# A change to a kernel

A Trainium2 kernel in raw Bass. Each change is traced through the code before it is run; then its result is given, and at the end why.

## The inputs

From the reference program:

~~~python
D_MODEL = 1024
BATCH = 1
SEQ = 256
DEPTH = 2
CHUNK = 64
HG_HEADS = 4
HG_DK = 128
HG_W = HG_HEADS * HG_DK
RET_HEADS = 4
RET_DK = 128
RET_DV = 256
RET_QK = RET_HEADS * RET_DK
RET_V = RET_HEADS * RET_DV
ML_HEADS = 4
ML_DK = 128
ML_DV = 256
ML_QK = ML_HEADS * ML_DK
ML_V = ML_HEADS * ML_DV
CONV_W = 4
D_FF = 4 * D_MODEL
EPS = 1e-6
GATE_CAP = 15.0
ROPE_BASE = 10000.0
N_EVEN = (DEPTH + 1) // 2
N_ODD = DEPTH // 2
EVEN_IN = 4 * HG_W + 2 * RET_QK + 2 * RET_V
EVEN_OUT = HG_W + RET_V
ODD_IN = 2 * ML_QK + 2 * ML_V + 2 * ML_HEADS
DEPTH_2 = 1
N_HEADS = 8
HEAD_DIM = 128
ATTN_WIDTH = N_HEADS * HEAD_DIM
CONV_WIDTH = 1024
CONV_K = 3
MOBA_BLOCK = 256
MOBA_TOPK = 3
Q_CHUNK = 8
N_BUCKETS = 32
MAX_DISTANCE = 128
IN_WIDTHS = (ATTN_WIDTH, ATTN_WIDTH, ATTN_WIDTH, ATTN_WIDTH,
             CONV_WIDTH, CONV_WIDTH, CONV_WIDTH, CONV_WIDTH,
             D_MODEL, D_MODEL)
IN_COLS = sum(IN_WIDTHS)
IN_OFFSETS = tuple(int(o) for o in np.cumsum(IN_WIDTHS)[:-1])
def setup_inputs(seed=0):
    out = dict(first_inputs(seed))
    for name, value in second_inputs(seed + 1).items():
        if name != "x":
            out[name + "_2"] = value
    return out
def setup_inputs(seed=0):
    import zlib
    import numpy as np
    out = dict(_drawn_inputs(seed))
    spreads = {}
    factors = {'hg_lower_bound': 2.934,
     'od_conv_b': 7.458,
     'norm_g_2': 8.0,
     'rel_bias_2': 64.0,
     'w_o_attn_2': 3.774}
    for name, (base, spread) in spreads.items():
        noise = np.random.default_rng([zlib.crc32(name.encode()), seed]).standard_normal(out[name].shape)
        drawn = base * np.exp(spread * noise) if base else spread * noise
        out[name] = __import__('jax').numpy.asarray(drawn.astype(out[name].dtype))
    for name, factor in factors.items():
        out[name] = (out[name] * factor).astype(out[name].dtype)
    return out
~~~

## The kernel

This version passes the check below. Parts that the changes do not touch are left out, as marked.

~~~python
from contextlib import ExitStack
import numpy as np
import concourse.bass as bass
from concourse import mybir
F32 = mybir.dt.float32
F32R = mybir.dt.float32r
U8 = mybir.dt.uint8
ALU = mybir.AluOpType
ACT = mybir.ActivationFunctionType
AX_X = mybir.AxisListType.X
P = 128
D = 1024
SEQ = 256
KT = D // P
TT = SEQ // P
CHUNK = 64
HEADS = 4
# ... lines 18 to 20 left out
ATT_HEADS = 8
# ... lines 22 to 25 left out
UCOLS = 256
UELEMS = KT * UCOLS
RING = 4
AHEAD = 3
# ... lines 30 to 34 left out
T_IDENT = 2176
T_ONEHOT = 2304
T_MASKS = 2560
T_END = 3584
# ... lines 39 to 44 left out
ROWS1 = 121
R2_C, R2_NORM, R2_BADA, R2_CONVW = 0, 8, 16, 40
ROWS2 = 64
def shape_tables():
    f32 = np.float32
    tbl = np.zeros((P, T_END), f32)
    half = P // 2
# ... lines 52 to 80 left out
QK_ORDER = (0, 2, 1, 3)
def weight_units():
    A, B = "A", "B"
    us = []
    def cols(w, c0, n, role):
# ... lines 86 to 125 left out
UNITS = weight_units()
NU = len(UNITS)
A_OF = {}
SPLIT_OF = {}
for _u, _it in enumerate(UNITS):
    if _it[0] == "A":
        A_OF[_u] = len(A_OF)
    if _it[0] != "C":
        SPLIT_OF[_u] = len(SPLIT_OF)
# ... lines 135 to 138 left out
EVAC = {"hf": "act", "hq": "act", "hi": "act", "rq": "dve", "rk": "dve", "rv": "act", "hgate": "act",
# ... lines 140 to 142 left out
FORM = {r: "F" for r in EVAC} | {"hi": "T", "rv": "T", "mv": "T", "av": "T", "mc": "T", "ma": "T"}
EVAC_UNITS = {e: [u for u in A_OF if EVAC[UNITS[u][3]] == e] for e in ("act", "dve")}
A_UNITS = list(A_OF)
PHASE = {f"out{p}": p for p in range(7)}
PHASE_KT = (12, 32, 8, 32, 8, 8, 8)
def at(role, i=0):
    return next(u for u, it in enumerate(UNITS) if it[3] == role and it[4] == i)
# ... lines 150 to 156 stand in the diff
def build(nc, a, out):
    ctx = ExitStack()
    with ctx:
        cursor = [(nc.sbuf_base + 63) // 64 * 64]
        def place(name, shape, dt, at_byte=None):
            size = int(np.prod(shape[1:])) * (1 if dt == U8 else 4)
            if at_byte is None:
                at_byte = cursor[0]
                cursor[0] += (size + 31) // 32 * 32
            return nc.alloc_sbuf_tensor_at(name, list(shape), dt, offset=at_byte)
        raw = place("raw", (P, RING, UELEMS), F32)
        wh = place("wh", (P, RING, UELEMS), F32R)
        wl = place("wl", (P, RING, UELEMS), F32R)
        x = place("x", (P, TT, D), F32)
        hh = place("hh", (P, KT, SEQ), F32R)
        hl = place("hl", (P, KT, SEQ), F32R)
        y_at = cursor[0]
        yh = place("yh", (P, 12, SEQ), F32R)
        yl = place("yl", (P, 12, SEQ), F32R)
# ... lines 176 to 186 stand in the diff
        wg = place("wg", (P, KT, 8), F32)
        mod = place("mod", (P, 24), F32)
        cf = place("cf", (P, KT), F32)
        ones = place("ones", (P, 1), F32)
        eps = place("eps", (P, 1), F32)
        sd = place("sd", (P, 16), F32)
        st = place("st", (P, 16), F32)
        rs = place("rs", (P, 16), F32)
        lb = place("lb", (P, 3, HEADS), F32)
        lbs = place("lbs", (P, 4, HEADS), F32)
# ... lines 197 to 206 left out
        gs = place("gs", (P, KT), F32)
        mx = place("mx", (P, 2, 2), F32)
        sm = place("sm", (P, 2, 2), F32)
        assert cursor[0] <= nc.sbuf_usable_end, (cursor[0], nc.sbuf_usable_end)
        PS = [ctx.enter_context(nc.psum_tensor(f"bank{i}", [P, 512], F32)) for i in range(8)]
        scratch_dram = nc.dram_tensor("bias_scratch", (ATT_HEADS, 384), F32, kind="Internal").ap()
# ... lines 213 to 226 stand in the diff
        block = ctx.enter_context(nc.Block())
        wf = work[:, :, :].rearrange("p k t -> p (k t)")
        ar = arena[:, :]
        def view(lo, *dims):
# ... lines 231 to 236 left out
        rows1, rows2 = ar[:, 10240:10368], ar[:, 10368:10496]
        rel_in, onehot = ar[0:32, 10496:10504], ar[0:32, 10512:10768]
        u_row = ar[0:ATT_HEADS, 10768:11152]
# ... lines 240 to 270 left out
        fin_t, fin_gain, fin_gate = view(0, TT, D), view(4096, D), view(5120, D)
        fin_p, fin_junk = view(6144, TT, D), view(8192, TT, D)
        yg, junk_x, junk_y, grow = view(0, TT, D), view(2048, TT, D), view(6144, 4, 512), view(8192, D)
# ... lines 274 to 278 left out
        PRENORM = {at("hf"): 0, at("up0"): 1, at("mv"): 2, at("up1"): 3, at("aq"): 4}
# ... lines 280 to 289 left out
        LATE = (1, 2, 3)
# ... lines 291 to 295 left out
        def acc(t, half):
# ... lines 297 to 299 left out
        def half_of(half):
            return slice(512 * half, 512 * (half + 1))
# ... lines 302 to 308 left out
        def wait_acc(eng, p, t, half):
            if (t, half) == (1, 1):
                wait_used(eng, last_of(f"out{p}"))
            else:
                eng.wait_ge(S["acc"], 3 * p + 2 * t + half + 1)
# ... lines 314 to 317 left out
        def wait_evac(eng, u):
            eng.wait_ge(S["evac_act"] if EVAC[UNITS[u][3]] == "act" else S["evac_dve"], evac_value(u))
        def wait_used(eng, u):
            eng.wait_ge(S["used"], u + 1)
        def split_by(u):
            return LOW_OF[u][0]
        def wait_low(eng, u):
            eng.wait_ge(S["lo_" + LOW_OF[u][0]], LOW_OF[u][1])
        def unit_src(u):
            kind, w, c0, _, _ = UNITS[u]
            src = a[w]
# ... lines 329 to 353 stand in the diff
                    eng.dma_start(wg[:, :, :],
                                  a["od_w_in"][:, 3072:3080].rearrange("(k p) c -> p k c", p=P)).then_inc(S["d_wg"], 16)
                    eng.dma_start(gzb[:, :], a["gate_b"].broadcast_to([P, 8])).then_inc(S["d_wg"], 16)
                if u == at("mv"):
                    eng.wait_ge(S["y_src"], 6)
                    eng.dma_start(tables[:, 0:384], a["tbl"][:, T_CAUSAL:T_CAUSAL + 384]).then_inc(S["d_causal"], 16)
                for n, (v, i) in enumerate((("up0", 3), ("up0", 8), ("up1", 3), ("up1", 8))):
                    if u == at(v, i):
                        if n % 2 == 0:
                            eng.wait_ge(S["yl_pool"], y_pairs_before(2, False) if n == 0 else y_pairs_before(4, False))
                        else:
                            eng.wait_ge(S["x_n"], 4 * n)
                        src = a["rows1"]
                        eng.dma_start(grow, bass.AP(tensor=src.tensor, offset=src.offset + P * (16 * n + 8),
                                                    ap=[[0, P], [1, D]])).then_inc(S["d_grow"], 16)
                if u == at("aq", 1):
                    eng.wait_ge(S["mod"], 12)
                    eng.dma_start(gate_dram.rearrange("o (k p) -> p (o k)", p=P), mod[:, 16:24],
                                  allow_slow_non_contiguous=True).then_inc(S["d_gate"], 16)
                if u == at("out5"):
                    eng.wait_ge(S["aout"], ATT_HEADS)
                    eng.wait_ge(S["d_gate"], 16)
                    eng.dma_start(fin_gate, gate_dram.broadcast_to([P, D])).then_inc(S["d_gain"], 16)
                    eng.dma_start(fin_gain, a["final_gain"].broadcast_to([P, D])).then_inc(S["d_gain"], 16)
                if u == at("aq"):
                    eng.wait_ge(S["warg"], HEADS)
                    eng.wait_ge(S["gbm"], 1)
                    eng.wait_ge(S["d_u"], 16)
                    src = scratch_dram
                    eng.dma_start(bias[:, :, :], bass.AP(tensor=src.tensor, offset=src.offset,
                                                         ap=[[1, P], [384, ATT_HEADS], [1, SEQ]])).then_inc(S["d_bias"], 16)
                if u >= RING:
# ... lines 386 to 418 stand in the diff
                for g in range(2):
                    if g == 1 and between is not None:
                        between()
                    for k in range(KT):
                        first, last = k == 0, k == KT - 1
                        c = slice(g * P, (g + 1) * P)
                        if FORM[role] == "F":
                            dst = o[:, g * SEQ:(g + 1) * SEQ]
                            mm(dst, w_hi[:, k, c], hh[:, k, :], first, False)
                            mm(dst, w_hi[:, k, c], hl[:, k, :], False, False)
                            m = mm(dst, w_lo[:, k, c], hh[:, k, :], False, last)
                        else:
                            dst = o[:, g * UCOLS:(g + 1) * UCOLS]
                            mm(dst, hh[:, k, c], w_hi[:, k, :], first, False)
                            mm(dst, hh[:, k, c], w_lo[:, k, :], False, False)
                            m = mm(dst, hl[:, k, c], w_hi[:, k, :], False, last)
                m.then_inc(S["used"], 1)
            def mod_sums(u):
                i = UNITS[u][4]
                part = mod_part(i)
                for g in range(2):
                    m = mm(PS[2][:, 8 + 2 * i + g:9 + 2 * i + g], part[:, g * P:(g + 1) * P], ones[:, :], True, True)
                m.then_inc(S["used"], 1)
            def b_part(u, t, half, first, last):
                role, i = UNITS[u][3:]
                w_hi, w_lo = slot(wh, u, "B"), slot(wl, u, "B")
                kt = 2 * i if PHASE[role] not in (1, 3) else 2 * (i % 4)
                for k in range(2):
                    y_hi, y_lo = yh[:, kt + k, t * P:(t + 1) * P], yl[:, kt + k, t * P:(t + 1) * P]
                    mm(acc(t, half)[:, :], y_hi, w_hi[:, k, half_of(half)], first and k == 0, False)
                    mm(acc(t, half)[:, :], y_hi, w_lo[:, k, half_of(half)], False, False)
                    m = mm(acc(t, half)[:, :], y_lo, w_hi[:, k, half_of(half)], False, last and k == 1)
                return m
            def b_forward(u):
                i = UNITS[u][4]
                end = u == last_of("out4")
                for t in range(TT):
                    for half in range(2):
                        m = b_part(u, t, half, i == 0, end)
                        if end and (t, half) != (1, 1):
                            m.then_inc(S["acc"], 1)
                m.then_inc(S["used"], 1)
# ... lines 461 to 466 stand in the diff
                        m = b_part(u, t, half, False, True)
                        m.then_inc(S["used"] if (t, half) == (1, 1) else S["acc"], 1)
            def merged_turn(t):
                for half in range(2):
                    eng.wait_ge(S["merged"], 2 * t + half + 1)
                    for j in range(4):
                        m = eng.transpose(m_bank(t, half)[:, j * P:(j + 1) * P],
                                          merged[:, t, 512 * half + j * P:512 * half + (j + 1) * P], ident[:, :])
                    m.then_inc(S["mturn"], 1)
# ... lines 476 to 496 stand in the diff
                return mm(dst, col.broadcast_to([P, P]), ident[:, :], True, True)
            def x_spread(n):
                eng.wait_ge(S["x_rs"], n)
                spread(PS[3][:, 0:P], rs[:, 0:1])
                spread(PS[3][:, P:2 * P], rs[:, 1:2]).then_inc(S["x_bc"], 1)
            def x_turn(n):
                for t in range(TT):
                    for k in range(KT):
                        if n in LATE:
                            if k % 4 == 0:
                                eng.wait_ge(S["x_n"], 4 * (n - 1) + 2 * t + k // 4 + 1)
                        elif k == 0:
                            eng.wait_ge(S["x_w"], (2 if n == 4 else 0) + t + 1)
                        src = x if n in LATE else work_t
# ... lines 511 to 521 stand in the diff
                dst = PS[2 + i % 2]
                if i >= 2:
                    eng.wait_ge(S["pred"], i - 1)
                if lv != 7:
# ... lines 526 to 541 left out
            def gated_out():
                eng.wait_ge(S["pred"], len(items))
                for h in range(HEADS):
                    dst = PS[2 + h // 2][:, (h % 2) * SEQ:(h % 2 + 1) * SEQ]
# ... lines 546 to 623 left out
            def ml_spread():
# ... lines 625 to 627 left out
            def att_scores(h):
                if h == 0:
                    wait_evac(eng, last_of("ak"))
                if h >= 2:
                    eng.wait_ge(S["lg"], h - 1)
# ... lines 633 to 635 left out
            def att_turn(h):
                eng.wait_ge(S["p"], h + 1)
                if h >= 2:
                    eng.wait_ge(S["pt"], h - 1)
# ... lines 640 to 643 left out
            def att_out(h):
                eng.wait_ge(S["pt"], h + 1)
                if h >= 2:
                    eng.wait_ge(S["aout_v"], h - 1)
                pt, o = wf[:, 768 + 384 * (h % 2):768 + 384 * (h % 2 + 1)], PS[6 + h % 2]
                mm(o[:, 0:SEQ], a_v[:, 0, h * P:(h + 1) * P], pt[:, 0:SEQ], True, False)
                mm(o[:, P:2 * P], a_v[:, 1, h * P:(h + 1) * P], pt[:, SEQ:SEQ + P], False, True).then_inc(S["aout"], 1)
            for u in range(NU):
                kind, _, _, role, i = UNITS[u]
                if role in ("up0", "mv", "up1", "aq") and i == 0:
                    x_turn(1 + ("up0", "mv", "up1", "aq").index(role))
                if u == at("out6"):
                    b_last()
                if role == "out6":
                    continue
                if kind != "C":
# ... lines 660 to 674 stand in the diff
                    p = PHASE[role]
                    if p in (1, 3):
                        eng.wait_ge(S["yl_dve"], (p // 2) * 16 + i + 1)
                    else:
                        eng.wait_ge(S["yl_pool"], y_pairs_before(p, False) + i + 1)
                    if i == 0 and p == 4:
                        eng.wait_ge(S["aout_v"], ATT_HEADS)
# ... lines 682 to 691 left out
                if u == at("rgate"):
                    wait_evac(eng, last_of("rv"))
# ... lines 694 to 734 left out
        def _(eng):
            steps = [0]
            def link(ins):
                steps[0] += 1
                ins.then_inc(S["step_dve"], 1)
                eng.wait_ge(S["step_dve"], steps[0])
            def tt(o, x, y, op):
                return eng.tensor_tensor(o, x, y, op)
            def ts(o, x, c1, c2, op0, op1=ALU.bypass):
                return eng.tensor_scalar(o, x, c1, c2, op0, op1)
            def stt(o, x, c, y, op0, op1):
                return eng.scalar_tensor_tensor(out=o, in0=x, scalar=c, in1=y, op0=op0, op1=op1)
# ... lines 747 to 755 stand in the diff
                wait_used(eng, u - RING)
                eng.wait_ge(S["c_act"], 1)
                w, o = slot(raw, u, "C"), mod_part(UNITS[u][4])
                link(ts(o, w[:, 0, :], cf[:, 0:1], None, ALU.mult))
                for k in range(1, KT - 1):
                    link(stt(o, w[:, k, :], cf[:, k:k + 1], o, ALU.mult, ALU.add))
                stt(o, w[:, KT - 1, :], cf[:, KT - 1:KT], o, ALU.mult, ALU.add).then_inc(S["lo_ada"], 1)
# ... lines 763 to 767 left out
            def x_root(n):
                eng.wait_ge(S["x_sd"], n + 2)
                eng.reciprocal(rs[:, 0:2], sd[:, 0:2]).then_inc(S["x_rs"], 1)
            def prenorm(n):
                if n in (0, 4):
                    for t in range(TT):
# ... lines 774 to 779 stand in the diff
                        if k % 2 == 0:
                            eng.wait_ge(S["hh"], KT * n + k + 2)
                        ts(h_shift[:, k, :], x_bank(n, k), gain(n, k), mod[:, k:k + 1], ALU.mult, ALU.add).then_inc(S["hpart"], 1)
                        eng.wait_ge(S["hpart"], k + 1)
                        tt(hl[:, k, :], h_shift[:, k, :], hh[:, k, :].bitcast(F32), ALU.subtract).then_inc(S["hl"], 1)
                    else:
                        if k % 2 == 0:
                            eng.wait_ge(S["hh"], KT * n + k + 2)
                        stt(hl[:, k, :], x_bank(n, k), gain(n, k), hh[:, k, :].bitcast(F32), ALU.mult,
                            ALU.subtract).then_inc(S["hl"], 1)
# ... lines 790 to 792 left out
            def postnorm(n):
                eng.wait_ge(S["d_grow"], 16 * (n + 1))
                for t in range(TT):
                    for half in range(2):
                        eng.wait_ge(S["ysq"], 4 * n + 2 * t + half + 1)
                        m = tt(yg[:, t, half_of(half)], acc(t, half)[:, :], grow[:, half_of(half)], ALU.mult)
                    eng.wait_ge(S["ysd"], 2 * n + t + 1)
                    link(m)
                    link(eng.reciprocal(rs[:, 2 + t:3 + t], sd[:, 2 + t:3 + t]))
                    for half in range(2):
                        stt(x[:, t, half_of(half)], yg[:, t, half_of(half)], rs[:, 2 + t:3 + t], x[:, t, half_of(half)],
                            ALU.mult, ALU.add).then_inc(S["x_n"], 1)
# ... lines 805 to 821 stand in the diff
                dst = r_qk[:, 2 * i:2 * i + 2, which, :]
                tmp = scr2[:, 2 + i % 2, :].rearrange("p (h t) -> p h t", h=2)
                ps = bank(u)[:, :].rearrange("p (h t) -> p h t", h=2)
                half = P // 2
                def both(x):
                    return x.unsqueeze(1).broadcast_to([x.shape[0], 2, SEQ])
                if i == 0 and which == 0:
                    eng.wait_ge(S["d_tables"], 16)
                link(tt(dst, ps, both(cosT), ALU.mult))
                link(tt(tmp[0:half], ps[half:P], both(sinT[half:P]), ALU.mult))
                tt(tmp[half:P], ps[0:half], both(sinT[0:half]), ALU.mult).then_inc(S["evac_dve"], 1)
                eng.wait_ge(S["evac_dve"], evac_value(u))
                tt(dst, dst, tmp, ALU.add).then_inc(S["rope"], 1)
            def conv_taps(u):
                i = UNITS[u][4]
                pair = QK_ORDER[i]
                ps = m_raw[:, i % 2, :, :]
                tt(ps, bank(u)[:, :].rearrange("p (h t) -> p h t", h=2), x_rms(2), ALU.mult).then_inc(S["evac_dve"], 1)
# ... lines 840 to 969 left out
            def before(u):
# ... lines 971 to 1031 left out
                if u == at("mog", 3):
# ... lines 1033 to 1038 left out
                    tt(by_t, rs[:, 0:8].rearrange("p (h t) -> p t h", t=2), gden[:, :, :], ALU.mult).then_inc(S["mc"], 1)
# ... lines 1040 to 1052 left out
            for u in range(-AHEAD, NU):
# ... lines 1054 to 1063 left out
                for s in splits_at(u):
                    if split_by(s) == "dve":
                        split(s)
                    if split_by(s) == "ada":
# ... lines 1068 to 1073 stand in the diff
                    eng.wait_ge(S["lowe"], 1)
                    link(tt(lbs[:, 2, :], lb[:, 0, :], lb[:, 1, :], ALU.add))
                    link(tt(lbs[:, 2, :], lbs[:, 2, :], lb[:, 2, :], ALU.add))
                    link(eng.reciprocal(lbs[:, 3, :], lbs[:, 2, :]))
                    link(tt(lbs[:, 0, :], lb[:, 0, :], lbs[:, 3, :], ALU.mult))
                    link(ts(lbs[:, 1, :], lbs[:, 0, :], -1.0, 1.0, ALU.mult, ALU.add))
                if u < 0:
                    continue
                if PRENORM.get(u) in LATE:
                    x_root(PRENORM[u])
                    eng.wait_ge(S["x_bc"], PRENORM[u])
# ... lines 1085 to 1112 left out
                elif role == "cg":
                    wait_evac(eng, u)
                    eng.wait_ge(S["evac_dve"], evac_value(u - 1))
                    pair = c_y[:, 2 * i:2 * i + 2, :].rearrange("p k t -> p (k t)")
# ... lines 1117 to 1165 left out
                if u == last_of("out4"):
                    eng.wait_ge(S["yl_pool"], y_pairs_before(5, False))
                    for t in range(TT):
                        for half in range(2):
                            wait_acc(eng, 4, t, half)
                            tensor(y_conv[:, t, half_of(half)], acc(t, half)[:, :]).then_inc(S["acc_free4"], 1)
                if role == "mc":
# ... lines 1173 to 1176 left out
                    if i == 3:
                        link(m)
            eng.wait_ge(S["d_gain"], 32)
            for t in range(TT):
                for half in range(2):
                    c = half_of(half)
# ... lines 1183 to 1210 stand in the diff
                if n in (0, 4):
                    for t in range(TT):
                        if n == 0:
                            eng.wait_ge((S["d_x0"], S["d_x1"])[t], 16)
                        else:
                            eng.wait_ge(S["x_n"], 4 * (n - 1) + 2 * t + 2)
                        squares(junk_x[:, t, :], x[:, t, :], 4 + t, S["x_ssq"])
                        eng.wait_ge(S["x_ssq"], 2 * n + t + 1)
# ... lines 1219 to 1224 stand in the diff
                    if n == 4:
                        act(hh[:, k, :], x_bank(n, k), ACT.Identity, scale=gs[:, k:k + 1],
                            bias=mod[:, k:k + 1]).then_inc(S["hh"], 1)
                    else:
                        c = R_NORM + 16 * n + k
# ... lines 1230 to 1235 stand in the diff
                        wait_acc(eng, n, t, half)
                        squares(junk_y[:, 2 * t + half, :], acc(t, half)[:, :], 2 * t + half, S["ysq"])
                        if half == 0:
                            eng.wait_ge(S["ysq"], 4 * n + 2 * t + 1)
                            act(st[:, 8 + t:9 + t], st[:, 2 * t:2 * t + 1], ACT.Identity, scale=1.0 / D,
                                bias=eps[:, 0:1]).then_inc(S["yb"], 1)
                    eng.wait_ge(S["ysq"], 4 * n + 2 * t + 2)
# ... lines 1243 to 1248 stand in the diff
                elif p == 5:
                    eng.wait_ge(S["aout_v"], 2 * i + 2)
                    wait_used(eng, at("out4", i))
                eng.copy(flat2(yh, i), y_source(p, i)).then_inc(S["yh"], 1)
# ... lines 1253 to 1263 left out
            eng.dma_start(scratch_dram, u_row).then_inc(S["d_u"], 16)
            def before(u):
                if u == at("rgate", 1):
                    eng.wait_ge(S["rout"], 4)
                    for h in range(HEADS):
                        eng.copy(r_o[:, h, :, :].rearrange("p a b -> p (a b)"), PS[4 + h][:, :]).then_inc(S["rev"], 1)
# ... lines 1270 to 1275 left out
                if u == at("mv", 2):
                    eng.wait_ge(S["gz"], 1)
                    act(gcap[:, :, :], gz[:, :, :], ACT.Tanh, scale=1.0 / CAP).then_inc(S["gcap"], 1)
                    eng.wait_ge(S["gz"], 2)
                    act(glf[:, :, :], gz[:, :, 4:8], ACT.Exp, scale=-1.0).then_inc(S["gle"], 1)
                    eng.wait_ge(S["gle"], 1)
                    act(glf[:, :, :], glf[:, :, :], ACT.Ln, bias=ones[:, 0:1]).then_inc(S["gsp"], 1)
                for h in range(HEADS):
# ... lines 1284 to 1289 left out
                    if u == at("mog", 1 + h // 2):
                        eng.wait_ge(S["mout"], h + 1)
                        eng.wait_ge(S["msc"], HEADS)
                        eng.copy(m_o[:, 2 * h:2 * h + 2, :].rearrange("p k t -> p (k t)"), PS[5 + h % 2][:, :]).then_inc(S["mev"], 1)
                        act(m_sq[:, h, :], PS[5 + h % 2][:, :], ACT.Square).then_inc(S["mev"], 1)
                if u == at("mog", 3):
                    eng.wait_ge(S["mvar"], 1)
                    root(sd[:, 0:8], gc[:, :], RET_DV).then_inc(S["msd"], 1)
# ... lines 1298 to 1302 left out
                for h in range(ATT_HEADS):
                    if u == a_unit(h) + 4:
# ... lines 1305 to 1307 left out
                        eng.copy(wf[:, 768 + 384 * (h % 2):768 + 384 * (h % 2 + 1)], PS[4 + h % 2][:, 0:384]).then_inc(S["pt"], 1)
# ... lines 1309 to 1315 left out
            for u in range(-AHEAD, NU):
# ... lines 1317 to 1321 left out
                if u == at("out6"):
                    merged_high(0)
                for s in splits_at(u):
                    if s in SPLIT_OF and s >= 2:
# ... lines 1326 to 1333 stand in the diff
                before(u)
                if u < 0:
                    continue
                if EVAC.get(role) == "act":
                    wait_used(eng, u)
                ps = bank(u)[:, :] if u in A_OF else None
                pair = ps.rearrange("p (h t) -> p h t", h=2) if u in A_OF else None
                if role == "hf":
                    act(g_qk[:, 2 * i:2 * i + 2, 1, :], pair, ACT.Sigmoid).then_inc(S["evac_act"], 1)
                elif role == "hq":
                    act(g_qk[:, 2 * i:2 * i + 2, 0, :], pair, ACT.Silu).then_inc(S["evac_act"], 1)
                    if i == 1:
                        act(cf[:, :], col2[:, R2_C:R2_C + KT], ACT.Silu).then_inc(S["c_act"], 1)
                elif role == "hi":
                    eng.copy(g_v[:, :, i * UCOLS:(i + 1) * UCOLS], pair).then_inc(S["evac_act"], 1)
                elif role == "rv":
                    eng.copy(r_v[:, :, i * UCOLS:(i + 1) * UCOLS], pair).then_inc(S["evac_act"], 1)
                elif role == "hgate":
                    act(g_gate[:, 512 * i:512 * (i + 1)], ps, ACT.Silu).then_inc(S["evac_act"], 1)
                elif role == "rgate":
                    if i == 0:
                        eng.wait_ge(S["d_u"], 16)
                    act(r_gate[:, 2 * i:2 * i + 2, :], pair, ACT.Silu).then_inc(S["evac_act"], 1)
# ... lines 1357 to 1403 left out
                if u == at("rgate", 3):
                    eng.wait_ge(S["hout"], 1)
                    for b in range(2):
                        eng.copy(g_o[:, 512 * b:512 * (b + 1)], PS[2 + b][:, :]).then_inc(S["hev"], 1)
# ... lines 1408 to 1427 left out
            for t in range(TT):
                for half in range(2):
                    c = half_of(half)
                    eng.wait_ge(S["fin_x"], 2 * t + half + 1)
                    squares(fin_junk[:, t, c], x[:, t, c], 2 * t + half, S["fin_ssq"])
                    if half == 0:
                        eng.wait_ge(S["fin_ssq"], 2 * t + 1)
                        act(st[:, 10 + t:11 + t], st[:, 2 * t:2 * t + 1], ACT.Identity, scale=1.0 / D,
                            bias=eps[:, 0:1]).then_inc(S["fin_b"], 1)
                eng.wait_ge(S["fin_ssq"], 2 * t + 2)
# ... lines 1438 to 1451 stand in the diff
                eng.tensor_tensor(flat2(yl, i), y_source(p, i), flat2(yh, i).bitcast(F32), ALU.subtract).then_inc(S["yl_pool"], 1)
            for u in range(-AHEAD, NU):
                role, i = UNITS[u][3:] if u >= 0 else ("", 0)
# ... lines 1455 to 1481 left out
def kernel(**inputs):
# ... lines 1483 to 1485 left out
    tbl = shape_tables()
# ... lines 1487 to 1508 left out
~~~

## The check

Each version is built for the chip and then run in the instruction-level simulator with its race detector on. The run must end, and the outputs must be finite and agree with the reference within bounds. A version can fail by a data race, a semaphore race, a deadlock, NaN or inf, wrong values, a read of memory that it has not written, or a refusal by the build. The simulator fills memory that was never written with NaN and refuses most reads of bytes that still belong to an earlier tile.

## Change 1, to the kernel above

~~~diff
--- before.py
+++ after.py
@@ -150,7 +150,12 @@
 def last_of(role):
     return max(u for u, it in enumerate(UNITS) if it[3] == role)
 ENDS = {last_of(f"out{p}"): p for p in (0, 1, 2, 3, 5)}
+OWN = (NU - 2, NU - 1)
 def splits_at(u):
+    if u == NU - 6:
+        return [NU - 3, NU - 2]
+    if u >= NU - 5:
+        return [NU - 1] if u == NU - 5 else []
     if u in ENDS:
         return []
     return [s for s in ([u + AHEAD - 1] if u - 1 in ENDS else []) + [u + AHEAD] if 0 <= s < NU]
@@ -176,11 +181,13 @@
         scr1 = place("scr1", (P, 4, 512), F32, y_at + 4096)
         scr2 = place("scr2", (P, 4, 512), F32, y_at + 12288 + 4096)
         work = place("work", (P, KT, SEQ), F32)
+        wl_end = place("wl_end", (P, UELEMS), F32R, cursor[0] - 8192)
         arena = place("arena", (P, 11264), F32)
         tables = place("tables", (P, 1792), F32)
         masks_at = cursor[0]
         masks = place("masks", (P, 8, P), U8)
         bias = place("bias", (P, ATT_HEADS, SEQ), F32, masks_at - 7168)
+        wh_end = place("wh_end", (P, UELEMS), F32R, masks_at - 7168)
         ident = place("ident", (P, P), F32)
         col1 = place("col1", (P, ROWS1), F32)
         col2 = place("col2", (P, ROWS2), F32)
@@ -213,14 +220,14 @@
         gate_dram = nc.dram_tensor("gate_scratch", (1, D), F32, kind="Internal").ap()
         names = (
             "raw0 raw1 raw2 raw3 hi lo_dve lo_pool used evac_act evac_dve "
-            "d_x0 d_x1 d_small d_tables d_causal d_wg d_u d_bias d_out d_grow d_gate "
+            "d_x0 d_x1 d_rows d_small d_tables d_causal d_wg d_u d_bias d_out d_grow d_gate "
             "const d_masks masks cols colsT step_dve lo_ada mod x_ssq x_sd x_rs x_bc x_w x_n x_t hh hl hpart wk "
             "ysq yb ysd yh yl_pool yl_dve yl6 acc mturn "
             "low lowe c_act f lf k_hg b diff e q k smm pred hout hev hsq hst hsd hrs "
             "rope rmm rsum rdec rout rev rst rsd rrs y_src sq "
             "conv og msum gmm gz gcap gsp gbm g gT M Mb fls fl warg w msc ms mout mev mst mvar msd mc mbc qk "
             "u asc lg mxn gle aexp p tr pt aout aout_v mcm merged acc_free4 acc_free5 d_gain "
-            "fin_x fin_ssq fin_b fin_sd fin_rs fin_o"
+            "fin_x fin_ssq fin_b fin_sd fin_rs fin_g fin_act fin_dve"
         ).split()
         S = {n: ctx.enter_context(nc.semaphore("s_" + n)) for n in names}
         raw_sem = [S["raw0"], S["raw1"], S["raw2"], S["raw3"]]
@@ -329,25 +336,35 @@
             if kind != "B":
                 return src[:, c0:c0 + UCOLS].rearrange("(k p) c -> p k c", p=P)
             return src[c0:c0 + 2 * P, :].rearrange("(k p) c -> p k c", p=P)
+        def part(t, u):
+            if u in OWN and t is not raw:
+                if u == OWN[0]:
+                    return (hh if t is wh else hl)[:, :, :].rearrange("p k t -> p (k t)")
+                return (wh_end if t is wh else wl_end)[:, :]
+            return t[:, u % RING, :]
         def slot(t, u, kind):
-            return t[:, u % RING, :].rearrange("p (k c) -> p k c", k=2 if kind == "B" else KT)
+            return part(t, u).rearrange("p (k c) -> p k c", k=2 if kind == "B" else KT)
+        def wait_home(eng, u):
+            if u in OWN:
+                wait_used(eng, last_of("ma"))
+                eng.wait_ge(S["lg"], ATT_HEADS)
+                eng.wait_ge(S["p"], ATT_HEADS)
+                eng.wait_ge(S["pt"], ATT_HEADS)
+            elif u >= RING:
+                wait_used(eng, u - RING)
         def bank(u):
             return PS[A_OF[u] % 2]
         @block.sync
         def _(eng):
             eng.dma_start(x[:, 0, :], a["x"][0:P, :]).then_inc(S["d_x0"], 16)
+            eng.dma_start(ident[:, :], a["tbl"][:, T_IDENT:T_IDENT + P]).then_inc(S["d_rows"], 16)
             eng.dma_start(x[:, 1, :], a["x"][P:2 * P, :]).then_inc(S["d_x1"], 16)
-            small = (
-                (ident[:, :], a["tbl"][:, T_IDENT:T_IDENT + P]),
-                (rows1[0:ROWS1, :], a["rows1"]),
-                (rows2[0:ROWS2, :], a["rows2"]),
-                (rel_in, a["rel_bias"]),
-                (onehot, a["tbl"][0:32, T_ONEHOT:T_ONEHOT + SEQ]),
-            )
-            for dst, src in small:
-                eng.dma_start(dst, src).then_inc(S["d_small"], 16)
+            eng.dma_start(rows1[0:ROWS1, :], a["rows1"]).then_inc(S["d_rows"], 16)
             for u in range(NU):
                 if u == 1:
+                    eng.dma_start(rows2[0:ROWS2, :], a["rows2"]).then_inc(S["d_small"], 16)
+                    eng.dma_start(rel_in, a["rel_bias"]).then_inc(S["d_small"], 16)
+                    eng.dma_start(onehot, a["tbl"][0:32, T_ONEHOT:T_ONEHOT + SEQ]).then_inc(S["d_small"], 16)
                     eng.dma_start(g_lf, a["tbl"][:, T_MASKS:T_END]).then_inc(S["d_masks"], 16)
                 if u == RING:
                     eng.dma_start(tables[:, :], a["tbl"][:, 0:T_CAUSAL]).then_inc(S["d_tables"], 16)
@@ -386,33 +403,53 @@
                     wait_low(eng, u - RING)
                 eng.dma_start(slot(raw, u, UNITS[u][0]), unit_src(u)).then_inc(raw_sem[u % RING], 16)
             for t in range(TT):
-                for half in range(2):
-                    eng.wait_ge(S["fin_o"], 2 * t + half + 1)
-                    eng.dma_start(out[t * P:(t + 1) * P, half_of(half)], fin_t[:, t, half_of(half)]).then_inc(S["d_out"], 16)
+                for half, done in enumerate((S["fin_act"], S["fin_dve"])):
+                    if (t, half) != (1, 0):
+                        eng.wait_ge(done, t + 1)
+                        eng.dma_start(out[t * P:(t + 1) * P, half_of(half)], fin_t[:, t, half_of(half)]).then_inc(S["d_out"], 16)
             eng.wait_ge(S["d_out"], 64)
         @block.tensor
         def _(eng):
             def mm(o, l, r, start, stop):
                 return eng.matmul(o, l, r, start=start, stop=stop, skip_group_check=True)
             def a_first(u, norm):
-                w_hi, w_lo, o = slot(wh, u, "A"), slot(wl, u, "A"), bank(u)
-                def both(w, h, k, first=False, last=False):
+                units = (u,) if norm == 0 else (u, u + 1)
+                def both(v, w, h, k, first=False, last=False):
+                    o = bank(v)
                     for g in range(2):
                         c, dst = slice(g * P, (g + 1) * P), o[:, g * SEQ:(g + 1) * SEQ]
-                        if FORM[UNITS[u][3]] == "F":
+                        if FORM[UNITS[v][3]] == "F":
                             m = mm(dst, w[:, k, c], h[:, k, :], first and g == 0, last)
                         else:
                             m = mm(dst, h[:, k, c], w[:, k, :], first and g == 0, last)
                     return m
-                wait_low(eng, u)
-                for k in range(KT):
-                    eng.wait_ge(S["hh"], KT * norm + k + 1)
-                    both(w_hi, hh, k, first=k == 0)
-                    both(w_lo, hh, k)
-                for k in range(KT):
-                    eng.wait_ge(S["hl"], KT * norm + k + 1)
-                    m = both(w_hi, hl, k, last=k == KT - 1)
-                m.then_inc(S["used"], 1)
+                def low_products(v):
+                    for k in range(KT):
+                        eng.wait_ge(S["hl"], KT * norm + k + 1)
+                        m = both(v, slot(wh, v, "A"), hl, k, last=norm != 0 and k == KT - 1)
+                    return m
+                for v in units:
+                    if v != u:
+                        eng.wait_ge(S["hi"], SPLIT_OF[v] + 1)
+                        wait_evac(eng, A_UNITS[A_OF[v] - 2])
+                    if norm != 0:
+                        wait_low(eng, v)
+                    for k in range(KT):
+                        eng.wait_ge(S["hh"], KT * norm + k + 1)
+                        both(v, slot(wh, v, "A"), hh, k, first=k == 0)
+                        if norm != 0:
+                            both(v, slot(wl, v, "A"), hh, k)
+                if norm == 0:
+                    low_products(u)
+                    wait_low(eng, u)
+                    for k in range(KT):
+                        m = both(u, slot(wl, u, "A"), hh, k, last=k == KT - 1)
+                    m.then_inc(S["used"], 1)
+                    return
+                if norm in LATE:
+                    x_spread(norm)
+                for v in units:
+                    low_products(v).then_inc(S["used"], 1)
             def a_forward(u, between):
                 role, i = UNITS[u][3:]
                 w_hi, w_lo, o = slot(wh, u, "A"), slot(wl, u, "A"), bank(u)
@@ -461,6 +498,8 @@
             def b_end(u):
                 for t in range(TT):
                     for half in range(2):
+                        if PHASE[UNITS[u][3]] == 5 and (t, half) == (1, 1):
+                            merged_turn(0)
                         m = b_part(u - 1, t, half, False, False)
                         if (t, half) == (1, 1):
                             m.then_inc(S["used"], 1)
@@ -476,21 +515,19 @@
             def b_last():
                 first = at("out6")
                 for t in range(TT):
-                    merged_turn(t)
                     eng.wait_ge(S["yl6"], 2 * t + 2)
-                    for pair in range(2 if t == 0 else 1):
-                        units = range(first + 2 * pair, first + 2 * pair + 2) if t == 0 else range(first, NU)
-                        if t == 0:
-                            for u in units:
+                    for half in range(2):
+                        for u in range(first, NU):
+                            if (t, half) == (0, 0):
                                 eng.wait_ge(S["hi"], SPLIT_OF[u] + 1)
                                 wait_low(eng, u)
-                        for half in range(2):
-                            for u in units:
-                                m = b_part(u, t, half, u == first, u == NU - 1)
-                                if (t, half) == (1, 1):
-                                    m.then_inc(S["used"], 1)
-                            if (t == 1 or pair == 1) and (t, half) != (1, 1):
-                                m.then_inc(S["acc"], 1)
+                            m = b_part(u, t, half, u == first, u == NU - 1)
+                            if (t, half) == (1, 1):
+                                m.then_inc(S["used"], 1)
+                        if (t, half) != (1, 1):
+                            m.then_inc(S["acc"], 1)
+                        if (t, half) == (0, 0):
+                            merged_turn(1)
             def all_sums(dst, sq, first=True, last=True):
                 return mm(dst, ones[:, 0:1].broadcast_to([P, P]), sq, first, last)
             def spread(dst, col):
@@ -511,11 +548,12 @@
                         m = eng.transpose(x_bank(n, k)[:, t * P:(t + 1) * P], src[:, t, k * P:(k + 1) * P], ident[:, :])
                         if t == 1 and k % 2 == 1:
                             m.then_inc(S["x_t"], 1)
-            eng.wait_ge(S["d_small"], 16 * 5)
-            eng.transpose(PS[2][:, 0:ROWS1], rows1[0:ROWS1, :], ident[0:ROWS1, 0:ROWS1])
+            eng.wait_ge(S["d_rows"], 32)
+            eng.transpose(PS[2][:, 0:ROWS1], rows1[0:ROWS1, :], ident[0:ROWS1, 0:ROWS1]).then_inc(S["colsT"], 1)
+            x_turn(0)
+            eng.wait_ge(S["d_small"], 16 * 3)
             eng.transpose(PS[2][:, P:P + ROWS2], rows2[0:ROWS2, :], ident[0:ROWS2, 0:ROWS2])
             mm(PS[3][0:ATT_HEADS, 0:SEQ], rel_in, onehot, True, True).then_inc(S["colsT"], 1)
-            x_turn(0)
             eng.wait_ge(S["const"], 2)
             def level_scores(i):
                 half, lv = items[i]
@@ -660,15 +698,15 @@
                     eng.wait_ge(S["hi"], SPLIT_OF[u] + 1)
                 if u not in PRENORM:
                     wait_low(eng, u)
+                if u - 1 in PRENORM and PRENORM[u - 1] != 0:
+                    continue
                 if kind == "A":
                     if A_OF[u] >= 2:
                         wait_evac(eng, A_UNITS[A_OF[u] - 2])
                     if u in PRENORM:
                         a_first(u, PRENORM[u])
                     else:
-                        a_forward(u, {at("mog", 3): ml_spread,
-                                      at("up0", 1): lambda: x_spread(1), at("mv", 1): lambda: x_spread(2),
-                                      at("up1", 1): lambda: x_spread(3)}.get(u))
+                        a_forward(u, {at("mog", 3): ml_spread}.get(u))
                 elif kind == "C":
                     mod_sums(u)
                 else:
@@ -747,9 +785,8 @@
             def split(u):
                 eng.wait_ge(raw_sem[u % RING], 16 * (u // RING + 1))
                 eng.wait_ge(S["hi"], SPLIT_OF[u] + 1)
-                if u >= RING:
-                    wait_used(eng, u - RING)
-                tt(wl[:, u % RING, :], raw[:, u % RING, :], wh[:, u % RING, :].bitcast(F32),
+                wait_home(eng, u)
+                tt(part(wl, u), part(raw, u), part(wh, u).bitcast(F32),
                    ALU.subtract).then_inc(S["lo_dve"], 1)
             def mod_rows(u):
                 eng.wait_ge(raw_sem[u % RING], 16 * (u // RING + 1))
@@ -774,6 +811,10 @@
                         eng.wait_ge(S["x_sd"], {0: 0, 4: 5}[n] + t + 1)
                         link(eng.reciprocal(rs[:, t:t + 1], sd[:, t:t + 1]))
                         ts(work_t[:, t, :], x[:, t, :], rs[:, t:t + 1], None, ALU.mult).then_inc(S["x_w"], 1)
+                    if n == 0:
+                        eng.wait_ge(S["colsT"], 1)
+                        tensor(col1[:, :], PS[2][:, 0:ROWS1]).then_inc(S["cols"], 1)
+                        eng.wait_ge(S["cols"], 1)
                 for k in range(KT):
                     if n == 4:
                         eng.wait_ge(S["x_t"], 4 * n + k // 2 + 1)
@@ -805,17 +846,16 @@
             eng.memset(ones[:, :], 1.0).then_inc(S["const"], 1)
             eng.memset(eps[:, :], EPS).then_inc(S["const"], 1)
             link(eng.memset(u_row, -MASKED))
-            eng.wait_ge(S["colsT"], 1)
             tensor = eng.tensor_copy
-            tensor(col1[:, :], PS[2][:, 0:ROWS1]).then_inc(S["cols"], 1)
-            tensor(col2[:, :], PS[2][:, P:P + ROWS2]).then_inc(S["cols"], 1)
-            tensor(u_row[:, P - 1:P - 1 + SEQ], PS[3][0:ATT_HEADS, 0:SEQ]).then_inc(S["u"], 1)
-            eng.wait_ge(S["cols"], 2)
             low = [col1[:, R_LOWER + HEADS * r:R_LOWER + HEADS * (r + 1)] for r in range(3)]
-            link(tt(lbs[:, 2, :], low[0], low[1], ALU.max))
-            link(tt(lbs[:, 2, :], lbs[:, 2, :], low[2], ALU.max))
-            for r in range(3):
-                tt(lb[:, r, :], low[r], lbs[:, 2, :], ALU.subtract).then_inc(S["low"], 1)
+            def small_columns():
+                eng.wait_ge(S["colsT"], 2)
+                tensor(col2[:, :], PS[2][:, P:P + ROWS2]).then_inc(S["cols"], 1)
+                tensor(u_row[:, P - 1:P - 1 + SEQ], PS[3][0:ATT_HEADS, 0:SEQ]).then_inc(S["u"], 1)
+                link(tt(lbs[:, 2, :], low[0], low[1], ALU.max))
+                link(tt(lbs[:, 2, :], lbs[:, 2, :], low[2], ALU.max))
+                for r in range(3):
+                    tt(lb[:, r, :], low[r], lbs[:, 2, :], ALU.subtract).then_inc(S["low"], 1)
             prenorm(0)
             def rope(u):
                 i, which = UNITS[u][4], 0 if UNITS[u][3] == "rq" else 1
@@ -1068,6 +1108,8 @@
                         mod_rows(s)
                 if u == at("out6"):
                     merged_low(1)
+                if u == -AHEAD:
+                    small_columns()
                 if u == -1:
                     eng.wait_ge(S["d_masks"], 16)
                     tensor(masks[:, :, :].rearrange("p l t -> p (l t)"), g_lf).then_inc(S["masks"], 1)
@@ -1183,28 +1225,27 @@
                     wait_acc(eng, 6, t, half)
                     link(tt(fin_p[:, t, c], acc(t, half)[:, :], fin_gate[:, c], ALU.mult))
                     tt(x[:, t, c], x[:, t, c], fin_p[:, t, c], ALU.add).then_inc(S["fin_x"], 1)
+                tt(fin_p[:, t, half_of(0)], x[:, t, half_of(0)], fin_gain[:, half_of(0)], ALU.mult).then_inc(S["fin_g"], 1)
                 eng.wait_ge(S["fin_sd"], t + 1)
-                link(eng.reciprocal(rs[:, 8 + t:9 + t], sd[:, 10 + t:11 + t]))
-                for half in range(2):
-                    c = half_of(half)
-                    stt(fin_t[:, t, c], x[:, t, c], rs[:, 8 + t:9 + t], fin_gain[:, c], ALU.mult,
-                        ALU.mult).then_inc(S["fin_o"], 1)
+                eng.reciprocal(rs[:, 8 + t:9 + t], sd[:, 10 + t:11 + t]).then_inc(S["fin_rs"], 1)
+                eng.wait_ge(S["fin_rs"], t + 1)
+                c = half_of(1)
+                stt(fin_t[:, t, c], x[:, t, c], rs[:, 8 + t:9 + t], fin_gain[:, c], ALU.mult,
+                    ALU.mult).then_inc(S["fin_dve"], 1)
         @block.scalar
         def _(eng):
             def act(o, x, f, **more):
                 return eng.activation(o, x, f, **more)
             def high(u):
                 eng.wait_ge(raw_sem[u % RING], 16 * (u // RING + 1))
-                if u >= RING:
-                    wait_used(eng, u - RING)
-                eng.copy(wh[:, u % RING, :], raw[:, u % RING, :]).then_inc(S["hi"], 1)
+                wait_home(eng, u)
+                eng.copy(part(wh, u), part(raw, u)).then_inc(S["hi"], 1)
             def root(o, stat, n):
                 return act(o, stat, ACT.Sqrt, scale=1.0 / n, bias=eps[:, 0:1])
             def squares(o, x, col, done):
                 act(o, x, ACT.Square, accum_out=st[:, col:col + 1]).then_inc(done, 1)
             def x_root(n):
-                for t in range(TT):
-                    squares(junk_x[:, t, :], x[:, t, :], 4 + t, S["x_ssq"])
+                squares(junk_x[:, 1, :], x[:, 1, :], 5, S["x_ssq"])
                 eng.wait_ge(S["x_ssq"], 2 * n + 2)
                 root(sd[:, 0:2], st[:, 4:6], D).then_inc(S["x_sd"], 1)
             def prenorm(n):
@@ -1219,6 +1260,7 @@
                         root(sd[:, t:t + 1], st[:, 4 + t:5 + t], D).then_inc(S["x_sd"], 1)
                 if n == 0:
                     high(0)
+                    eng.wait_ge(S["cols"], 1)
                 for k in range(KT):
                     if k % 2 == 0:
                         eng.wait_ge(S["x_t"], 4 * n + k // 2 + 1)
@@ -1230,6 +1272,8 @@
                         act(hh[:, k, :], x_bank(n, k), ACT.Copy, scale=col1[:, c:c + 1]).then_inc(S["hh"], 1)
                 if n == 0:
                     high(1)
+                if n in LATE:
+                    x_root(n)
             def postnorm(n):
                 for t in range(TT):
                     for half in range(2):
@@ -1243,6 +1287,9 @@
                     eng.wait_ge(S["yb"], 2 * n + t + 1)
                     act(sd[:, 2 + t:3 + t], st[:, 2 * t + 1:2 * t + 2], ACT.Sqrt, scale=1.0 / D,
                         bias=st[:, 8 + t:9 + t]).then_inc(S["ysd"], 1)
+                if n + 1 in LATE:
+                    eng.wait_ge(S["x_n"], 4 * n + 2)
+                    squares(junk_x[:, 0, :], x[:, 0, :], 4, S["x_ssq"])
             def y_high(p, i):
                 if p in (0, 2, 4):
                     eng.wait_ge(S["y_src"], {0: 0, 2: 6, 4: 10}[p] + i + 1)
@@ -1326,8 +1373,6 @@
                         high(s)
                 if u == at("out6"):
                     merged_high(1)
-                if PRENORM.get(u) in LATE:
-                    x_root(PRENORM[u])
                 if u == -1:
                     eng.wait_ge(S["low"], 3)
                     act(lb[:, :, :], lb[:, :, :], ACT.Exp).then_inc(S["lowe"], 1)
@@ -1438,14 +1483,20 @@
                 eng.wait_ge(S["fin_b"], t + 1)
                 act(sd[:, 10 + t:11 + t], st[:, 2 * t + 1:2 * t + 2], ACT.Sqrt, scale=1.0 / D,
                     bias=st[:, 10 + t:11 + t]).then_inc(S["fin_sd"], 1)
+                eng.wait_ge(S["fin_g"], t + 1)
+                eng.wait_ge(S["fin_rs"], t + 1)
+                act(fin_t[:, t, half_of(0)], fin_p[:, t, half_of(0)], ACT.Copy,
+                    scale=rs[:, 8 + t:9 + t]).then_inc(S["fin_act"], 1)
+                if t == 1:
+                    eng.wait_ge(S["fin_act"], 2)
+                    eng.dma_start(out[P:2 * P, half_of(0)], fin_t[:, 1, half_of(0)]).then_inc(S["d_out"], 16)
         @block.gpsimd
         def _(eng):
             def split(u):
                 eng.wait_ge(raw_sem[u % RING], 16 * (u // RING + 1))
                 eng.wait_ge(S["hi"], SPLIT_OF[u] + 1)
-                if u >= RING:
-                    wait_used(eng, u - RING)
-                eng.tensor_tensor(wl[:, u % RING, :], raw[:, u % RING, :], wh[:, u % RING, :].bitcast(F32),
+                wait_home(eng, u)
+                eng.tensor_tensor(part(wl, u), part(raw, u), part(wh, u).bitcast(F32),
                                   ALU.subtract).then_inc(S["lo_pool"], 1)
             def y_low(p, i):
                 eng.wait_ge(S["yh"], y_pairs_before(p, True) + i + 1)
~~~

### Trace

1. Hunks in order.
 - `OWN`, `splits_at`: split schedule of the last units.
 - `wl_end`, `wh_end`: aliases at `cursor[0] - 8192` and `masks_at - 7168`.
 - Semaphores: `d_rows`, `fin_g`, `fin_act`, `fin_dve` added, `fin_o` dropped.
 - `part`, `slot`, `wait_home`; sync start split into `d_rows` and `d_small`; output DMAs.
 - `a_first`: two units for later norms, `x_spread` inside; `b_end`, `b_last`: `merged_turn` moved.
 - PE start: rows1 to `PS[2]`, `x_turn(0)`, then rows2 to `PS[2]` and bias to `PS[3]`; the PE loop gains a `continue`.
 - DVE: `split`, `col1` copy inside `prenorm(0)`, `small_columns`, final phase.
 - ACT: `high`, `x_root`, `prenorm`, `postnorm`, final phase and one output DMA; Pool: `split`.

2. Aliases. `work` takes 8*256*4 = 8192 bytes, and `wl_end` starts 8192 below the cursor, so it covers `work` exactly. `tables` is 1792*4 = 7168 and `masks` 1024, so `wh_end` covers those 8192 bytes, as `bias` does. No space grows. `hh` and `hl` are 2048 elements and fit one unit.

3. Are those homes free when written? `wait_home` waits on `used` past the last "ma" unit, and on `lg`, `p`, `pt` at 8. `lg` covers the reads of `bias`. `pt` only covers the copy into `wf`, while `att_out` on PE still reads it. However, `split` also waits on the raw semaphore of unit NU-1; sync issues that load after `eng.wait_ge(S["aout"], ATT_HEADS)` at out5. That closes the `work` reads. Whether "ma" follows "mc" is in left-out lines.

4. Split order. Four out6 units make NU-4 to NU-1. At NU-6 units NU-3 and NU-2 are split, at NU-5 unit NU-1, at NU-4 none: each once, ascending. Raw NU-1 waits for the low part of NU-5, which was split at NU-8. No cycle shows.

5. `b_end` for phase 5 calls `merged_turn(0)` before (1,1), needing `merged` at 2. By then PE has raised `acc` for (0,0), (0,1) and (1,0), which are the inputs of row tile 0. `merged_turn(1)` follows (0,0) of out6; its inputs need out5 finished, and it is. Bank choice and the producer of `merged` are left out; nothing printed contradicts the order.

6. `a_first` for LATE norms. Unit u+1 was split at u-2, so its `hi` and low waits can be met. Does `x_spread`, writing `PS[3]`, now precede DVE reads of `x_bank`? It waits for `x_rs` at n. In the earlier version DVE ran `x_root(n)` and then waited for `x_bc`, which PE raised only after all `hl`; so DVE must issue its `hl` work before `x_root`, or that version would deadlock. The Trainium skill's TensorE page lists VectorE as strict FIFO, and `x_rs` is raised by the reciprocal behind those operations. ACT reads are covered by the `hh` waits. Closed.

7. Norm counters. Norm 0 gives `x_ssq` 2; norm 1 gets its third increment in `postnorm(0)` after `x_n` reaches 2, and its fourth in `x_root`. `root` waits for 4. `x_sd` reaches 3, and DVE waits n+2 = 3. Tile 1 of `x` is finished since the `hh` loop waited on `x_t`, whose transposes waited for `x_n` 4. Closed.

8. Final phase. DVE rewrites half 0 of `fin_p` with x times gain; the earlier x write lies before a linked operation of half 1. ACT waits for `fin_g` and `fin_rs` before its Copy. Half 1 is read after the `fin_rs` wait. Sync sends three blocks, ACT one: 64 on `d_out`, and only the full 64 is awaited.

9. Start of PE and DVE. PE runs:
 `eng.transpose(PS[2][:, 0:ROWS1], ...)` raising `colsT` to 1, then `x_turn(0)`, then `eng.wait_ge(S["d_small"], 16 * 3)`, then `eng.transpose(PS[2][:, P:P + ROWS2], ...)`.
 DVE runs, in `prenorm(0)`: scale tile 0 (`x_w` 1), scale tile 1 (`x_w` 2), wait `colsT` 1, then `tensor(col1[:, :], PS[2][:, 0:ROWS1])` raising `cols` to 1.
 Data arrive correctly: ident and rows1 are covered by `d_rows` 32, and ACT waits for `cols` 1 before its scale reads.

10. Is the `col1` read of bank 2 ordered against the rows2 write to bank 2? PE's waits up to that write are `d_rows`, `x_w` 1 and 2, and `d_small`. `x_w` 2 is raised before the copy starts, so it proves nothing about the copy. The `d_small` DMAs are issued by sync at unit 1 with no wait on DVE. No PE wait on `cols` stands between. In the other direction, DVE waits only for `colsT` 1, raised before the rows2 transpose. The pair is unordered both ways.

11. Does sharing the bank matter, since columns 0:121 and 128:192 are disjoint? The Trainium skill's PSUM page says a TensorE write and a VectorE access to one bank and quadrant at once collide whatever the columns, and asks for guarding by bank. Both accesses start at partition 0 and share quadrants. Both row transposes formerly came before the single `colsT` increment, so the bank was quiet when DVE read it. The kernel elsewhere respects banks: the DVE `hl` loop waits for `KT * n + k + 2` at even k, so ACT has left both k of a bank before DVE reads either.

12. Timing. After `x_w` 2 PE still has eight tile-1 transposes to make, and the small DMAs may land late, so an actual overlap may be rare. That is luck of schedule, not an order. Whether `x_bank(0, k)` also uses bank 2 is in left-out lines.

13. Later parts of the start: `small_columns` waits for `colsT` 2, then reads `PS[2]` and `PS[3]`; `low` comes from `col1`, already waited for by `cols` 1. ACT uses `col2` for `cf` much later. Closed. The `continue` for u+1 skips later hooks of that PE iteration; whether any existed at those units is in left-out lines.

14. Weighing: aliases, counters, final phase and the early spread close on printed lines, but for the order of "ma" and "mc" that step 3 leaves open. The one open pair is the DVE read of `PS[2]` for `col1` against the PE write of rows2 into the same bank. It is met at the very start. The forecast is a data race by PSUM bank conflict, with doubt left because the bytes are disjoint and the overlap in time is only possible.

Verdict before the run: it fails with a data race (chance of passing: 40 in 100).

### Result

The version failed with a data race.

~~~text
PsumBankConflict: PSUM bank conflict (core 0): PE WRITE(bank2) and the earlier DVE READ(bank2) both use PSUM bank 2, partitions 0-31, and nothing orders them: the earlier instruction is DVE instruction #8 and engine PE is only synchronized with DVE instructions through #7.
Prior Instruction I-7912 : DVE TensorCopy wait:S[s_colsT]>=1 out=[dt.float32@col1_67_set:[[121, 128], [1, 121]]] in=[dt.float32@bank2_set:[[512, 128], [1, 121]]]  update:S[s_cols]++1
Current Instruction I-492 :  PE Matmult wait:S[s_d_small]>=48 out=[dt.float32@bank2_set+128:[[512, 128], [1, 64]]] in=[dt.float32@ident_66_set:[[128, 64], [1, 64]], dt.float32@arena_61_set+10368:[[11264, 64], [1, 128]]] start_tensor_calc=True stop_tensor_calc=True is_transpose=True tile_size=(64, 128) tile_position=(0, 0) 
~~~

## Trying a fix

Steps 9 to 11 of the trace hold. DVE instruction #8, I-7912, is the `col1` copy that raises `s_cols` to 1; I-492 is the `rows2` transpose waiting only for `s_d_small` 48. PE's `x_w` knowledge ends at #7. A PE wait for `cols` 1 before that transpose supplies the missing order.

~~~diff
--- before.py
+++ after.py
@@ -553,4 +553,5 @@
             x_turn(0)
             eng.wait_ge(S["d_small"], 16 * 3)
+            eng.wait_ge(S["cols"], 1)
             eng.transpose(PS[2][:, P:P + ROWS2], rows2[0:ROWS2, :], ident[0:ROWS2, 0:ROWS2])
             mm(PS[3][0:ATT_HEADS, 0:SEQ], rel_in, onehot, True, True).then_inc(S["colsT"], 1)
~~~

The wait puts the bank 2 write after the DVE read. It closes no cycle: the copy needs `colsT` 1 and the work behind `x_w` 2, all available before PE stops here. The second `cols` increment follows `colsT` 2, hence this wait, so the count is safe. Readers of the second result already wait for `colsT` 2. The doubt is a later fault hidden by this early stop, in the moved turns, the early spread or the aliased homes. Chance of passing: 70 in 100.

The patched version deadlocked.

~~~text
DeadlockException: Deadlock detected!
simulate(): machine quiescent with 11 timeline(s) still parked — deadlock:
  Core 0: DVE is stuck at I-8615 (EventSemaphore, just before kernel.py:785): s_gmm (Sem183) is 0 and must be >= 1. Nothing found on this core adds to it.
  Core 0: ACT is stuck at I-10015 (Activation, kernel.py:1239): s_gz (Sem184) is 0 and must be >= 1. DVE I-8617 (TensorScalarPtr, kernel.py:785) would add 1, but comes 2 instructions after I-8615, where DVE is stuck; 1 more instruction would add to it.
  Core 0: PE is stuck at I-3446 (EventSemaphore, just before kernel.py:414): s_gsp (Sem186) is 0 and must be >= 1. ACT I-10019 (Activation, kernel.py:1239) would add 1, but comes 3 instructions after I-10015, where ACT is stuck.
[cut]
~~~

### A second try, on top of the first

The run shows that the first fault is gone: no bank 2 conflict is reported, and a deadlock that it hid now shows. The printed message is cut. DVE waits at I-8615 for `s_gmm` 1 and nothing adds to it. ACT waits for `s_gz`, whose increment lies behind that wait; PE waits for `s_gsp`, whose increment lies behind ACT's. The change added `continue` for every unit after a nonzero `PRENORM` unit: "up0" 1, "mv" 1, "up1" 1 and "aq" 1. It was meant to skip only `a_forward`, since `a_first` already computes both units, but it also skips the rest of the iteration. The increment of `gmm` is likely a left-out hook at "mv" 1. The repair must keep all four iterations running and drop only their second product, so the test belongs on `a_forward`.

~~~diff
--- before.py
+++ after.py
@@ -700,6 +700,4 @@
                 if u not in PRENORM:
                     wait_low(eng, u)
-                if u - 1 in PRENORM and PRENORM[u - 1] != 0:
-                    continue
                 if kind == "A":
                     if A_OF[u] >= 2:
@@ -707,5 +705,5 @@
                     if u in PRENORM:
                         a_first(u, PRENORM[u])
-                    else:
+                    elif PRENORM.get(u - 1, 0) == 0:
                         a_forward(u, {at("mog", 3): ml_spread}.get(u))
                 elif kind == "C":
~~~

Every hook after the product runs again, while `used` still rises once per unit, inside `a_first`. The repeated `wait_evac` was already met there, so it adds no cycle. The unit after "hf" keeps its `a_forward`, because its `PRENORM` value is 0. The remaining risk is a fault in later phases that this run never reached: `merged_turn(0)` inside `b_end`, the aliased homes or the final outputs. The message is also cut, which leaves some doubt. Chance of passing: 73 in 100.

The patched version passed the check.

The pass confirms both repairs together; the patched version was not run on a chip. They cure both faults. PE gives up starting the `rows2` transpose and the bias matmul beside the `col1` copy; the paired products stay. That the `gmm` increment sits at "mv" 1 was a guess at left-out lines. "The repair must keep all four iterations running" is not shown: the run exposes one missing increment, `gmm`. Nor is it printed that "aq" 1 is the unit after the first "aq" unit: the unit list is left out.

## Why change 1 failed

The rule that decides the first fault, in the message and on the Trainium skill's PSUM page, goes by bank and quadrant. Before the change both row transposes preceded the single `colsT` increment, so the bank was quiet when DVE read it. On a chip an overlap in time would raise `PSUM_COLLISION` and give wrong data, as the page reports; how often they would overlap is not run.

The second fault has its own rule: a wait can only be met if its increment is still issued. A `continue` in an unrolled loop drops all that the rest of the body would issue, not just the product it was added to avoid. Before the change these iterations ran to their end, with `a_forward` as one part.

The trace in hindsight. The forecast was right, by the true cause of the first failure. Steps 9 to 11 decided it, and the message confirms them.

Step 12's doubt over rare overlap is settled for the check, which objects to missing order and needs no overlap.

Step 5 counts (1,0) among the inputs of row tile 0, which is false: (1,0) belongs to row tile 1. The verdict does not rest on it.

Step 11's remark on the `hl` loop rests on the mapping of `x_bank`, which is left out; step 12 marks the same gap.

Step 13 raised the doubt about hooks skipped by `continue`, and the second run bears it out with a deadlock. Step 14 called the bank pair the one open point and left that doubt out of its weighing, so a second fault went unforecast. The patched version drops the `continue` and passes, with the move of `merged_turn(0)` from step 5 left in place.

To carry over. When a change splits one producer's increment so that a reader may start sooner, look for later writes by that producer to the same PSUM bank and quadrants. Each such write must be ordered after the read, by its own wait or through others, even where the columns are disjoint. When a change skips part of a loop body, check that no increment awaited elsewhere is skipped with it.
